# A change to a kernel

A Trainium2 kernel in raw Bass. Each change is traced through the code before it is run; then its result is given, and at the end why.

## The inputs

From the reference program:

~~~python
D_MODEL = 1024
BATCH = 1
SEQ = 512
DEPTH = 1
DEC_BATCH = 8
DEC_SEQ = 4
PAST_LEN = 4096
PAGE_SIZE = 128
D_MIX = D_MODEL
D_POOL = D_MIX // 2
D_CONV = D_MIX - D_POOL
POOL_WINDOWS = (2, 4, 8, 16)
N_POOL_GROUPS = len(POOL_WINDOWS)
POOL_GROUP = D_POOL // N_POOL_GROUPS
POOL_STATE = max(POOL_WINDOWS) - 1
N_CONV_HEADS = 8
CONV_W = 3
CONV_STATE = CONV_W - 1
D_IN = D_POOL + 3 * D_CONV
N_EXPERTS = 32
TOP_K = 4
D_FF = D_MODEL
SWIGLU_LIMIT = 7.0
SWIGLU_ALPHA = 1.702
MOE_BLOCK = 128
EPS = 1e-5
kernel_name = "hybrid_pool_shortconv_moe_adaln_step"
_drawn_inputs = setup_inputs
def setup_inputs(seed: int = 0) -> dict:
    key = jax.random.key(seed)
    ks = jax.random.split(key, 26)
    f32 = jnp.float32
    nrm = lambda k, shape, s: (jax.random.normal(k, shape, f32) * s)
    L = DEPTH
    return {
        "x_prompt": nrm(ks[0], (BATCH, SEQ, D_MODEL), 1.0),
        "x_sample": nrm(ks[1], (DEC_BATCH, DEC_SEQ, D_MODEL), 1.0),
        "state_pool": nrm(ks[2], (L, DEC_BATCH, POOL_STATE, D_POOL), 1.0),
        "state_conv": nrm(ks[3], (L, DEC_BATCH, CONV_STATE, D_CONV), 1.0),
        "c_prompt": nrm(ks[4], (BATCH, D_MODEL), 1.0),
        "c_sample": nrm(ks[5], (DEC_BATCH, D_MODEL), 1.0),
        "norm1": 1.0 + nrm(ks[6], (L, D_MODEL), 0.02),
        "norm2": 1.0 + nrm(ks[7], (L, D_MODEL), 0.02),
        "w_ada": nrm(ks[8], (L, D_MODEL, 6 * D_MODEL), 0.5 * D_MODEL ** -0.5),
        "b_ada": nrm(ks[9], (L, 6 * D_MODEL), 0.02),
        "w_in": nrm(ks[10], (L, D_MODEL, D_IN), D_MODEL ** -0.5),
        "w_pool": nrm(ks[11], (L, N_POOL_GROUPS, POOL_GROUP, POOL_GROUP), POOL_GROUP ** -0.5),
        "pool_scale": 1.0 + nrm(ks[12], (L, D_POOL), 0.1),
        "w_conv": nrm(ks[13], (L, CONV_W, D_CONV), CONV_W ** -0.5),
        "w_out": nrm(ks[14], (L, D_MIX, D_MODEL), D_MIX ** -0.5),
        "w_router": nrm(ks[15], (L, D_MODEL, N_EXPERTS), D_MODEL ** -0.5),
        "b_router": nrm(ks[16], (L, N_EXPERTS), 0.01),
        "w_gate": nrm(ks[17], (L, N_EXPERTS, D_MODEL, D_FF), D_MODEL ** -0.5),
        "b_gate": nrm(ks[18], (L, N_EXPERTS, D_FF), 0.02),
        "w_up": nrm(ks[19], (L, N_EXPERTS, D_MODEL, D_FF), D_MODEL ** -0.5),
        "b_up": nrm(ks[20], (L, N_EXPERTS, D_FF), 0.02),
        "w_down": nrm(ks[21], (L, N_EXPERTS, D_FF, D_MODEL), D_FF ** -0.5),
        "b_down": nrm(ks[22], (L, N_EXPERTS, D_MODEL), 0.02),
        "final_norm": 1.0 + nrm(ks[23], (D_MODEL,), 0.02),
    }
def setup_inputs(seed=0):
    import zlib
    import numpy as np
    out = dict(_drawn_inputs(seed))
    spreads = {}
    factors = {'norm2': 3.49,
     'b_router': 5.018,
     'b_gate': 8.0,
     'b_up': 8.0,
     'b_down': 28.159,
     'final_norm': 8.446}
    for name, (base, spread) in spreads.items():
        noise = np.random.default_rng([zlib.crc32(name.encode()), seed]).standard_normal(out[name].shape)
        drawn = base * np.exp(spread * noise) if base else spread * noise
        out[name] = __import__('jax').numpy.asarray(drawn.astype(out[name].dtype))
    for name, factor in factors.items():
        out[name] = (out[name] * factor).astype(out[name].dtype)
    return out
~~~

## The kernel

This version passes the check below. Parts that the changes do not touch are left out, as marked.

~~~python
import math
from contextlib import ExitStack
import concourse.bass as bass
from concourse import mybir
ALU = mybir.AluOpType
ACT = mybir.ActivationFunctionType
AX = mybir.AxisListType
F32 = mybir.dt.float32
F32R = mybir.dt.float32r
BF16 = mybir.dt.bfloat16
I32 = mybir.dt.int32
U32 = mybir.dt.uint32
P = 128
D = 1024
KT = D // P
SEQ = 512
DEC_B, DEC_T = 8, 4
NS = DEC_B * DEC_T
PT = SEQ // P
TT = PT + 1
NTOK = SEQ + NS
NC = 1 + DEC_B
# ... lines 23 to 27 left out
E = 32
TOPK = 4
# ... lines 30 to 32 left out
HALF = 512
CW = 256
# ... lines 35 to 38 left out
SLOTS = 6
KC = 2
MCH = KT // KC
SLOT_F = KC * D
XSLOTS = 12
TB = 32
SB = 3
CAP = SB * TB
MAX_OV = TOPK * NTOK // (CAP + 1)
Q = 4
QW = D // Q
PARTS = 6
SH1, SC1, G1, SH2, SC2, G2 = range(PARTS)
CPAD = P // Q
# ... lines 53 to 66 stand in the diff
    with top:
        def sem(name):
            return top.enter_context(nc.semaphore(name))
        def keep(name, shape, dt=F32):
            return top.enter_context(nc.sbuf_tensor(name, shape, dt))
        psum = top.enter_context(nc.psum_tensor("acc", [P, 8, HALF], F32))
        acc_g, acc_u, acc_y, tp = [psum[:, 2 * i:2 * i + 2, :] for i in range(4)]
        ring_a = keep("raw", [P, SLOTS * SLOT_F])
# ... lines 75 to 77 left out
        def slots(n, count=1):
            ring_, s = slot_of[n]
            return ring_[:, s * SLOT_F:(s + count) * SLOT_F]
        x_sb = keep("x_sb", [P, TT, D])
        mod_g2 = keep("mod_g2", [P, QW])
        bcol = keep("bcol", [P, 3, KT, E])
        ident = keep("ident", [P, P])
# ... lines 85 to 89 left out
        q_col = keep("q_col", [P, 1])
# ... lines 91 to 97 left out
        entry = keep("entry", [P, TT, TOPK, 4])
        gate_d = keep("gate_d", [P, TT, E])
        spill_row = keep("spill_row", [P, SB])
# ... lines 101 to 104 left out
        sel_p = keep("sel_p", [P, Q, P])
# ... lines 106 to 108 left out
        eps_c = keep("eps_c", [P, 1])
# ... lines 110 to 112 left out
        def sb(name, shape, dt=F32):
            return part.enter_context(nc.sbuf_tensor(name, shape, dt))
# ... lines 115 to 222 left out
        state_stored = sem("state_stored")
        state_sent = sem("state_sent")
# ... lines 225 to 228 left out
        rows_zeroed = sem("rows_zeroed")
# ... lines 230 to 243 left out
        at = {key: n for n, key in enumerate(order)}
# ... lines 245 to 277 left out
        def norm_rows(t):
            return P if t < PT else NS
# ... lines 280 to 318 left out
            def step(ins):
                step.n += 1
                ins.then_inc(pool_step, 1)
                pool.wait_ge(pool_step, step.n)
# ... lines 323 to 402 left out
        def _(act):
# ... lines 404 to 473 left out
            def leave(f, dst, dst_s):
# ... lines 475 to 477 left out
                act.activation(dst_s, z_sample[f % 2], ACT.Copy).then_inc(z_evac, 1)
            def by_seq(t_):
                return t_.rearrange("p (s t) -> p s t", t=DEC_T)
# ... lines 481 to 487 stand in the diff
            for g in range(GR):
                leave(GR + g, gate_c[:, g, 0:SEQ], by_seq(gate_c[:, g, SEQ:NTOK]))
# ... lines 490 to 495 left out
            for g in range(GR):
                act.activation(mix_t[g][:, SEQ:NTOK], tp[:, 0, g * NS:(g + 1) * NS], ACT.Identity,
                               scale=par[:, g:g + 1]).then_inc(pm_ready, 1)
# ... lines 499 to 541 left out
            def step(ins):
                step.n += 1
                ins.then_inc(dve_step, 1)
                dve.wait_ge(dve_step, step.n)
# ... lines 546 to 902 left out
        NCH = 3 * MCH
        TOTAL = E * NCH
        def pos(i, c):
            if isinstance(i, int) and i == 0:
                return c
            if isinstance(i, int) and i == E:
                return NCH * E - MCH + c - 2 * MCH
            return i * NCH + (c - MCH)
# ... lines 911 to 917 left out
        with ExitStack() as experts:
            def sb(name, shape, dt=F32):
                return experts.enter_context(nc.sbuf_tensor(name, shape, dt))
# ... lines 921 to 923 left out
            at_ = sb("at", [P, SB, KT, TB])
            g_sb = sb("g_sb", [P, SB, CW])
            u_sb = sb("u_sb", [P, SB, CW])
            a_sb = sb("a_sb", [P, SB, CW])
            s_sb = a_sb
            y_sb = sb("y_sb", [P, SB, CW])
# ... lines 930 to 932 left out
            bias_d = sb("bias_d", [P, CW])
            table = sb("table", [P, SB, E, 4])
# ... lines 935 to 940 left out
            pos_i = sb("pos_i", [P, TT, TOPK], U32)
            gates = sb("gates", [P, TT, TOPK])
# ... lines 943 to 950 stand in the diff
            made = picked[0][:, :, :].rearrange("p k d -> p (k d)")
# ... lines 952 to 954 left out
            fin_ss = sb("fin_ss", [P, TT])
            fin_rstd = sb("fin_rstd", [P, TT])
            warm = sb("warm", [P, 1])
            mm_done = sem("mm_done")
# ... lines 959 to 969 left out
# ... lines 970 to 981 stand in the diff
            fin_sqrt = sem("fin_sqrt")
            out_ready = sem("out_ready")
            out_stored = sem("out_stored")
# ... lines 985 to 993 left out
            act_ready = sem("act_ready")
            at_ready = sem("at_ready")
            y_added = sem("y_added")
            y_scaled = sem("y_scaled")
            y_idx_ready = sem("y_idx_ready")
            rows_filled = sem("rows_filled")
            y_stored = sem("y_stored")
            def flat(t):
                return t.rearrange("p b n -> p (b n)")
            gu_ps = [psum[:, b, :] for b in range(SB)]
            g_ps, u_ps = psum[:, 0:SB, 0:CW], psum[:, 0:SB, CW:2 * CW]
            y_ps, y_ps_last = psum[:, SB:2 * SB, 0:CW], g_ps
            g2_s_ps = psum[:, SB, 0:QW]
# ... lines 1007 to 1013 stand in the diff
            def ht_of(e):
                return ht_second if isinstance(e, int) and e == 1 else ht
            def at_e(t, e):
# ... lines 1017 to 1028 stand in the diff
            row_rank = sb("ov_row_rank", [P, 1])
            past_end = sb("ov_past_end", [P, 1])
            ov_chain = sem("ov_chain")
            ov_cleared = sem("ov_cleared")
            ov_member_ready = sem("ov_member_ready")
# ... lines 1034 to 1040 stand in the diff
            ov_bias_in = sem("ov_bias_in")
# ... lines 1042 to 1044 left out
            ov_act_tp = sem("ov_act_tp")
# ... lines 1046 to 1067 stand in the diff
                sp.wait_ge(h2_stored[0], 16 * ((TT + 1) // 2))
                sp.wait_ge(h2_stored[1], 16 * (TT // 2))
                sp.dma_start(fn_bc[:, :], final_norm.partition_broadcast(P)).then_inc(fn_loaded, 16)
# ... lines 1071 to 1078 left out
                with sp.Fori(2, E) as i:
                    for c in range(0, NCH, 2):
# ... lines 1081 to 1086 stand in the diff
                        sp.dma_start(ov_bias[:, m, :], b[0][bass.ds(e, 1), :].to_broadcast([P, D])).then_inc(ov_bias_in, 16)
# ... lines 1088 to 1108 stand in the diff
                pool.wait_ge(h2_stored[0], 16 * ((TT + 1) // 2))
# ... lines 1110 to 1112 left out
                def gather(e):
# ... lines 1114 to 1119 left out
                    for b in range(SB):
                        pool.indirect_dma_start(rows[:, b, :], None, h2_quarter,
# ... lines 1122 to 1128 stand in the diff
                    for b in range(SB):
# ... lines 1130 to 1144 stand in the diff
                    if not (isinstance(i, int) and i < 2):
                        scatter(i - 2)
# ... lines 1147 to 1150 left out
                for t in range(TT):
                    r = norm_rows(t)
                    for k in range(TOPK):
                        pool.indirect_dma_start(table_dram, bass.IndirectOffsetOnAxis(ap=pos_i[0:r, t, k:k + 1], axis=0),
# ... lines 1155 to 1168 stand in the diff
                    pool.wait_ge(ov_id, j + 1)
                    pool.nop(nofuse=True)
# ... lines 1171 to 1194 stand in the diff
                                   bias=q_col[:, 0:1]).then_inc(y_idx_ready, 1)
                def sigmoid(e):
# ... lines 1197 to 1199 left out
                    act.activation(s_sb[:, :, :], g_sb[:, :, :], ACT.Sigmoid, scale=ALPHA).then_inc(sig_done, 1)
                def step(i):
# ... lines 1202 to 1221 stand in the diff
                step(0)
                act.wait_ge(table_filled, 16 * TT * TOPK)
                for q in range(Q):
                    act.dma_start(table[q * TB:(q + 1) * TB, :, :, :].rearrange("s b e c -> s (b e c)"),
                                  table_dram.rearrange("(s j) c -> s (j c)", s=TB)).then_inc(table_loaded, 16)
                step(1)
                act.wait_ge(table_loaded, 16 * Q)
# ... lines 1229 to 1246 stand in the diff
                    act.wait_ge(ov_g_clipped, j + 1)
                    act.activation(ov_s, ov_g, ACT.Sigmoid, scale=ALPHA).then_inc(ov_sig, 1)
                    act.wait_ge(ov_act_tp, j + 1)
# ... lines 1250 to 1267 stand in the diff
                    chain.n += 1
                    ins.then_inc(route_step, 1)
                    dve.wait_ge(route_step, chain.n)
# ... lines 1271 to 1293 left out
                def turn_act(e):
                    dve.wait_ge(act_ready, e + 1)
                    if isinstance(e, int) and e == E - 1:
                        dve.transpose(ht[:, :, :, :], turned(a_sb)).then_inc(at_ready, 1)
                        return
# ... lines 1299 to 1325 stand in the diff
                    dve.wait_ge(bias_gu_ready, 2 * e + 1)
                    if not (isinstance(e, int) and e == 0):
# ... lines 1328 to 1330 left out
                def down_bias(e):
# ... lines 1332 to 1334 left out
                    if not (isinstance(e, int) and e == 0):
                        dve.wait_ge(y_added, e)
                    dve.transpose(bias_d[:, :], spread_d[:, :, :].rearrange("p j s -> p (j s)")).then_inc(bias_d_ready, 1)
                def plus(m):
                    return bias_gu[:, m:m + 1, :].to_broadcast([P, SB, CW])
# ... lines 1340 to 1359 stand in the diff
                    dve.wait_ge(g_read, i + 1)
                    dve.tensor_scalar(g_sb[:, :, :], g_sb[:, :, :], LIMIT, None, ALU.min).then_inc(g_clipped, 1)
                    dve.tensor_tensor(u_sb[:, :, :], u_ps, plus(1), ALU.add).then_inc(u_read, 1)
                    dve.wait_ge(u_read, i + 1)
                    dve.tensor_scalar(u_sb[:, :, :], u_sb[:, :, :], LIMIT, -LIMIT, ALU.min, ALU.max)\
                        .then_inc(glu_done, 1)
                    dve.wait_ge(sig_done, i + 1)
                    dve.tensor_tensor(g_sb[:, :, :], g_sb[:, :, :], s_sb[:, :, :], ALU.mult).then_inc(glu_done, 1)
                    dve.wait_ge(glu_done, 2 * i + 2)
                    if not first:
                        dve.wait_ge(at_ready, i)
                    dve.scalar_tensor_tensor(out=a_sb[:, :, :], in0=u_sb[:, :, :], scalar=1.0, in1=g_sb[:, :, :],
                                             op0=ALU.add, op1=ALU.mult).then_inc(act_ready, 1)
                    if not first and not last:
                        turn_rows(i + 1)
                    if not last:
                        gate_up_bias(i + 1)
# ... lines 1377 to 1383 stand in the diff
                chain(dve.scalar_tensor_tensor(out=rank_m[:, :, :], in0=rank_ps, scalar=1.0, in1=mask_bf[:, :, :],
# ... lines 1385 to 1402 left out
                chain(dve.tensor_copy(pos_i[:, :, :], pos_f[:, :, :]))
# ... lines 1404 to 1411 stand in the diff
                ids(1)
# ... lines 1413 to 1419 stand in the diff
                    chain(dve.scalar_tensor_tensor(out=nb[:, :], in0=cnt[:, :], scalar=float(CAP + k * P), in1=nb[:, :],
# ... lines 1421 to 1439 left out
                with dve.Fori(3, E - 1) as i:
# ... lines 1441 to 1453 stand in the diff
                        nonlocal k
                        k += 1
                        ins.then_inc(ov_chain, 1)
                        dve.wait_ge(ov_chain, CHAIN * j + k)
# ... lines 1458 to 1473 left out
                    link(dve.tensor_reduce(four[:, :], ov_y_ps[:, 0:2], AX.X, ALU.add))
# ... lines 1475 to 1480 stand in the diff
                    dve.tensor_scalar(ov_g, ov_g, LIMIT, None, ALU.min).then_inc(ov_g_clipped, 1)
                    dve.wait_ge(ov_mm, NCH * j + 2 * MCH)
# ... lines 1483 to 1485 left out
                    dve.tensor_tensor(ov_g, ov_g, ov_s, ALU.mult).then_inc(ov_act_ready, 1)
                    dve.wait_ge(ov_act_ready, 2 * j + 1)
                    dve.scalar_tensor_tensor(out=ov_u, in0=ov_u, scalar=1.0, in1=ov_g,
# ... lines 1489 to 1520 stand in the diff
                    pe.wait_ge(member_ready, e + 1)
# ... lines 1522 to 1548 left out
                def down(i):
# ... lines 1550 to 1556 left out
                    out_, x = (y_ps_last, ht) if last else (y_ps, at_)
                    for c in range(2 * MCH, NCH, 2):
# ... lines 1559 to 1567 left out
                        mm.then_inc(mm_done, 2)
# ... lines 1569 to 1576 stand in the diff
                mm.then_inc(g2_spread, 1)
# ... lines 1578 to 1585 left out
                def body(j):
# ... lines 1587 to 1596 left out
                    for c in range(NCH):
                        m = c // MCH
                        out_, x = (ov_g_ps, ov_u_ps, ov_y_ps)[m], (ov_ht, ov_ht, ov_at)[m]
# ... lines 1600 to 1609 left out
                        for kk in range(KC):
                            k = (c % MCH) * KC + kk
                            for h in range(2):
# ... lines 1613 to 1620 stand in the diff
_OUTS = [(1, SEQ, D), (DEC_B, DEC_T, D), (1, 1, PAST, DP), (1, 1, CPAST, DP),
# ... lines 1622 to 1638 left out
~~~

## The check

Each version is built for the chip and then run in the instruction-level simulator with its race detector on. The run must end, and the outputs must be finite and agree with the reference within bounds. A version can fail by a data race, a semaphore race, a deadlock, NaN or inf, wrong values, a read of memory that it has not written, or a refusal by the build. The simulator fills memory that was never written with NaN and refuses most reads of bytes that still belong to an earlier tile.

## Change 1, to the kernel above

~~~diff
--- before.py
+++ after.py
@@ -53,14 +53,13 @@
 ROWS = TOPK * NTOK
 SKIP = 1 << 20
 EXTRA = -(-(NTOK - CAP) // P)
-LATE = 3
+LATE = 2
 def hybrid_step(nc, x_prompt, x_sample, state_pool, state_conv, c_prompt, c_sample, norm1, norm2,
                 w_ada, b_ada, w_in, w_pool, pool_scale, w_conv, w_out, w_router, b_router,
                 w_gate, b_gate, w_up, b_up, w_down, b_down, final_norm,
                 y_prompt, y_sample, new_pool_prompt, new_conv_prompt, new_pool_sample, new_conv_sample):
     h2_dram = nc.dram_tensor("h2_rows", (NTOK, D), F32).ap()
     y_dram = nc.dram_tensor("expert_rows", (ROWS, D), F32).ap()
-    late_dram = nc.dram_tensor("late_rows", (NTOK + SB * P // Q, D), F32).ap()
     mod_dram = nc.dram_tensor("mod_rows", (3, NS + 1, D), F32).ap()
     table_dram = nc.dram_tensor("slot_table", (TB * SB * E, 4), F32).ap()
     top = ExitStack()
@@ -481,7 +480,7 @@
             for g in range(GR):
                 leave(g, uext[:, g, PAST:PAST + SEQ], uext_s[:, g, :, PAST:PAST + DEC_T])
             act.wait_ge(pool_step, POOL_STEPS)
-            for dram in (y_dram, late_dram):
+            for dram in (y_dram,):
                 rows_ = dram.rearrange("(p r) n -> p r n", p=P)
                 act.dma_start(rows_, zeros[:, :].unsqueeze(1).to_broadcast([P, rows_.shape[1], D]))\
                     .then_inc(rows_zeroed, 16)
@@ -943,8 +942,8 @@
             e_sum = sb("e_sum", [P, TT])
             nb = sb("nb", [P, E])
             ov_incl = sb("ov_incl", [P, E])
-            late_idx = [sb(f"late_idx{i}", [P, SB], U32) for i in range(LATE)]
-            g2_bc = sb("g2_bc", [P, D])
+            g2_q = sb("g2_q", [P, CW])
+            weight = sb("weight", [P, SB, CW])
             g2_bc_s = sb("g2_bc_s", [NS, D])
             fn_bc = sb("fn_bc", [P, D])
             picked.insert(0, sb("picked0", [P, TOPK, D]))
@@ -970,12 +969,15 @@
             g2_copied = sem("g2_copied")
             ov_listed = sem("ov_listed")
             fn_loaded = sem("fn_loaded")
-            picked_in = [sem(f"picked_in{b}") for b in range(2)]
+            picked_in = [sem(f"picked_in{t}") for t in range(TT)]
             sum_step = sem("sum_step")
             x_added = sem("x_added")
-            late_in = [sem(f"late_in{t}") for t in range(TT)]
-            late_step = sem("late_step")
-            late_set = sem("late_set")
+            weight_ready = sem("weight_ready")
+            numbered = sem("numbered")
+            oh_ready = sem("oh_ready")
+            rows_summed = sem("rows_summed")
+            tile_done = sem("tile_done")
+            s_weighted = sem("s_weighted")
             x2_ready = sem("x2_ready")
             fin_set = sem("fin_set")
             fin_sq = sem("fin_sq")
@@ -1007,7 +1009,6 @@
             id_ps = acc_y[:, 1, 0:2 * SB].rearrange("p (b i) -> p b i", i=2)
             h2_quarter = h2_dram.rearrange("r (q n) -> (r q) n", n=CW)
             y_quarter = y_dram.rearrange("r (q n) -> (r q) n", n=CW)
-            late_quarter = late_dram.rearrange("r (q n) -> (r q) n", n=CW)
             def turned(t):
                 return t[:, :, :].rearrange("p b (i k) -> p b k i", k=KT)
             ht_second = y_sb[:, :, :].rearrange("p b (k s) -> p b k s", s=TB)
@@ -1017,12 +1018,13 @@
                 return t[:, :, e:e + 1] if isinstance(e, int) else t[:, :, bass.ds(e, 1)]
             LOADS = DENSE_CH // SLOTS
             ov_rows, ov_ht, ov_at, ov_g = [picked[0][:, j, :] for j in range(TOPK)]
-            ov_s, ov_u, ov_y, ov_late = [picked[1][:, j, :] for j in range(TOPK)]
+            ov_s, ov_u, ov_y, ov_add = [picked[1][:, j, :] for j in range(TOPK)]
             ov_bias = ring_b[:, 0:3 * D].rearrange("p (m d) -> p m d", m=3)
             ov_member = sb("ov_member", [P, TT, P], BF16)
             held = sb("ov_held", [P, TT, 5], BF16)
             rest = sb("ov_rest", [P, TT, 1])
             ov_row_id = sb("ov_row_id", [P, 1], U32)
+            ov_tok = sb("ov_tok", [P, 1])
             four = sb("ov_four", [P, 1])
             ov_gate = sb("ov_gate", [P, 1])
             rel = sb("ov_rel", [P, TT, 1])
@@ -1034,7 +1036,10 @@
             ov_id_mm = sem("ov_id_mm")
             ov_id = sem("ov_id")
             ov_gathered = sem("ov_gathered")
-            ov_late_in = sem("ov_late_in")
+            ov_oh = sem("ov_oh")
+            ov_g2_mm = sem("ov_g2_mm")
+            ov_g2 = sem("ov_g2")
+            ov_tile = sem("ov_tile")
             ov_row_tp = sem("ov_row_tp")
             ov_ht_ready = sem("ov_ht_ready")
             ov_mm = sem("ov_mm")
@@ -1046,22 +1051,31 @@
             ov_at_ready = sem("ov_at_ready")
             ov_added = sem("ov_added")
             ov_weighted = sem("ov_weighted")
-            ov_summed = sem("ov_summed")
+            ov_scaled = sem("ov_scaled")
+            ov_x = sem("ov_x")
             ov_done = sem("ov_done")
             tp_flat, ov_g_ps, ov_u_ps, ov_y_ps = [flat(t[:, :, :]) for t in (tp, acc_g, acc_u, acc_y)]
-            def blocks(eng, body):
+            def blocks(eng, body, again):
                 eng.wait_ge(ov_listed, 1)
                 n = eng.value_load(n_ov_i[0:1, 0:1], min_val=0, max_val=MAX_OV)
                 with eng.If(n > 0):
+                    eng.wait_ge(out_stored, 16 * TT)
                     with eng.Fori(0, MAX_OV) as j:
                         with eng.If(j < n):
                             body(j)
-                            eng.wait_ge(ov_done, 16 * j + 16)
+                            eng.wait_ge(ov_done, j + 1)
                             eng.nop(nofuse=True)
-            late = [picked[t // TOPK][:, t % TOPK, :] for t in range(TT)]
-            square_out = picked[1][:, TOPK - 1, :]
-            def g2_of(t):
-                return (g2_bc if t < PT else g2_bc_s)[0:norm_rows(t), :]
+                    again()
+            picked_at = [picked[0], picked[1], slots(0, 2).rearrange("p (k d) -> p k d", k=TOPK), picked[0], picked[1]]
+            beside = slots(2, 2)
+            tokno = beside[:, 0:NTOK]
+            oh = beside[:, NTOK:NTOK + LATE * SB * NTOK].rearrange("p (e b n) -> p e b n", e=LATE, b=SB)
+            y_at = [y_sb, u_sb]
+            tile_ps = [psum[:, 4 * i:4 * i + 4, 0:CW] for i in range(2)]
+            out_at = [ring_a[:, t * D:(t + 1) * D] for t in range(TT)]
+            square_out = ring_a[:, TT * D:(TT + 1) * D]
+            def by_quarter(v):
+                return v.rearrange("p (q n) -> p q n", q=Q)
             @block.sync
             def _(sp):
                 sp.wait_ge(rank_done, 1)
@@ -1081,6 +1095,24 @@
                         load(i, c)
                 for c in range(2 * MCH, NCH, 2):
                     load(E, c)
+                sp.wait_ge(y_stored, 16 * SB * (E - LATE))
+                for t in range(TT):
+                    r = norm_rows(t)
+                    if t == 1:
+                        sp.wait_ge(state_stored, 16 * (2 + DEC_B))
+                        sp.wait_ge(state_sent, 16 * (1 + DEC_T))
+                    if t == 2:
+                        sp.wait_ge(mm_done, pos(E - 1, 2 * MCH - 1) + 1)
+                    if t >= 3:
+                        sp.wait_ge(tile_done, t - 2)
+                    sp.dma_start(picked_at[t][0:r, :, :].rearrange("p k d -> p (k d)"),
+                                 y_dram[TOPK * P * t:TOPK * (P * t + r), :].rearrange("(p k) d -> p (k d)", k=TOPK))\
+                        .then_inc(picked_in[t], 16)
+                def results(n):
+                    for t in range(TT):
+                        sp.wait_ge(out_ready, n * TT + t + 1)
+                        dst = y_prompt[0, t * P:(t + 1) * P, :] if t < PT else y_sample.rearrange("b t d -> (b t) d")
+                        sp.dma_start(dst, out_at[t][0:norm_rows(t), :]).then_inc(out_stored, 16)
                 def body(j):
                     e = sp.value_load(ov_expert_i[0:1, bass.ds(j, 1)], min_val=0, max_val=E - 1)
                     for m, b in enumerate((b_gate, b_up, b_down)):
@@ -1088,21 +1120,14 @@
                     for c in range(NCH):
                         if c >= SLOTS:
                             sp.wait_ge(ov_mm, NCH * j + (c - SLOTS + 1))
-                        else:
-                            sp.wait_ge(mm_done, TOTAL)
                         sp.dma_start(raw[c % SLOTS][:, :].rearrange("p (k n) -> p k n", k=KC),
                                      expert_src_plain("gud"[c // MCH], e, c % MCH)).then_inc(raw_loaded[c % SLOTS], 16)
-                sp.wait_ge(x_added, TT)
-                sp.wait_ge(y_stored, 16 * SB * E)
-                blocks(sp, body)
-                for t in range(TT):
-                    r = norm_rows(t)
-                    sp.dma_start(late[t][0:r, :], late_dram[t * P:t * P + r, :]).then_inc(late_in[t], 16)
-                for t in range(TT):
-                    sp.wait_ge(out_ready, t + 1)
-                    dst = y_prompt[0, t * P:(t + 1) * P, :] if t < PT else y_sample.rearrange("b t d -> (b t) d")
-                    sp.dma_start(dst, late[t][0:norm_rows(t), :]).then_inc(out_stored, 16)
+                def again():
+                    results(1)
+                    sp.wait_ge(out_stored, 16 * TT * 2)
+                results(0)
                 sp.wait_ge(out_stored, 16 * TT)
+                blocks(sp, body, again)
             @block.gpsimd
             def _(pool):
                 pool.wait_ge(rank_done, 1)
@@ -1122,7 +1147,7 @@
                                                 bass.IndirectOffsetOnAxis(ap=idx[:, b:b + 1], axis=0),
                                                 bounds_check=Q * NTOK - 1, oob_is_err=False).then_inc(row_gathered, 16)
                 def scatter(e):
-                    pool.wait_ge(y_scaled, SB * (e + 1))
+                    pool.wait_ge(y_scaled, e + 1)
                     pool.wait_ge(y_idx_ready, e + 1)
                     if not isinstance(e, int):
                         pool.nop(nofuse=True)
@@ -1130,15 +1155,6 @@
                         pool.indirect_dma_start(y_quarter, bass.IndirectOffsetOnAxis(ap=y_idx[:, b:b + 1], axis=0),
                                                 y_sb[:, b, :], None, bounds_check=Q * ROWS - 1, oob_is_err=False)\
                             .then_inc(y_stored, 16)
-                def add_late(e):
-                    pool.wait_ge(late_set, LATE)
-                    pool.wait_ge(y_scaled, SB * (e + 1))
-                    pool.wait_ge(y_stored, 16 * SB * e)
-                    for b in range(SB):
-                        pool.indirect_dma_start(late_quarter,
-                                                bass.IndirectOffsetOnAxis(ap=late_idx[e - E + LATE][:, b:b + 1], axis=0),
-                                                y_sb[:, b, :], None, bounds_check=Q * NTOK + SB * P - 1, oob_is_err=True,
-                                                compute_op=ALU.add).then_inc(y_stored, 16)
                 def step(i):
                     if not (isinstance(i, int) and i == E - 1):
                         gather(i + 1)
@@ -1155,14 +1171,14 @@
                                                 entry[0:r, t, k, :], None, bounds_check=TB * SB * E - 1,
                                                 oob_is_err=False).then_inc(table_filled, 16)
                 step(1)
-                pool.wait_ge(rows_zeroed, 32)
+                pool.wait_ge(rows_zeroed, 16)
                 step(2)
                 with pool.Fori(3, E - 1) as i:
                     step(i)
-                for e in range(E - LATE, E):
-                    add_late(e)
-                pool.wait_ge(x_added, TT)
-                pool.wait_ge(y_stored, 16 * SB * E)
+                step(E - 1)
+                pool.wait_ge(mm_done, pos(E - 1, 2 * MCH - 1) + 1)
+                pool.iota(tokno, pattern=[[Q, NTOK]], base=0, channel_multiplier=0,
+                          allow_small_or_imprecise_dtypes=True).then_inc(numbered, 1)
                 def body(j):
                     pool.memset(ov_rows, 0.0).then_inc(ov_cleared, 1)
                     pool.wait_ge(ov_cleared, j + 1)
@@ -1171,24 +1187,11 @@
                     pool.indirect_dma_start(ov_rows, None, h2_dram,
                                             bass.IndirectOffsetOnAxis(ap=ov_row_id[:, 0:1], axis=0),
                                             bounds_check=NTOK - 1, oob_is_err=False).then_inc(ov_gathered, 16)
-                    pool.indirect_dma_start(ov_late, None, late_dram,
-                                            bass.IndirectOffsetOnAxis(ap=ov_row_id[:, 0:1], axis=0),
-                                            bounds_check=NTOK - 1, oob_is_err=False).then_inc(ov_late_in, 16)
-                    pool.wait_ge(ov_summed, j + 1)
-                    pool.nop(nofuse=True)
-                    pool.indirect_dma_start(late_dram, bass.IndirectOffsetOnAxis(ap=ov_row_id[:, 0:1], axis=0),
-                                            ov_y, None, bounds_check=NTOK - 1, oob_is_err=False)\
-                        .then_inc(ov_done, 16)
-                blocks(pool, body)
+                blocks(pool, body, lambda: None)
             @block.scalar
             def _(act):
                 def y_out(e):
                     act.wait_ge(y_added, e + 1)
-                    for b in range(SB):
-                        gate = table[:, b, e:e + 1, 2] if isinstance(e, int) else table[:, b, bass.ds(e, 1), 2]
-                        act.activation(y_sb[:, b, :], y_sb[:, b, :], ACT.Copy, scale=gate).then_inc(y_scaled, 1)
-                    if isinstance(e, int) and e >= E - LATE:
-                        return
                     if not (isinstance(e, int) and e == 0):
                         act.wait_ge(y_stored, 16 * SB * e)
                     act.activation(y_idx[:, :].unsqueeze(2), at_e(table[:, :, :, 1], e), ACT.Identity,
@@ -1202,20 +1205,10 @@
                     if not (isinstance(i, int) and i < 2):
                         y_out(i - 2)
                     sigmoid(i)
-                def fetch(t):
-                    r = norm_rows(t)
-                    if t == 1:
-                        act.wait_ge(state_stored, 16 * (2 + DEC_B))
-                        act.wait_ge(state_sent, 16 * (1 + DEC_T))
-                    if t >= 2:
-                        act.wait_ge(x_added, t - 1)
-                    act.dma_start(picked[t % 2][0:r, :, :].rearrange("p k d -> p (k d)"),
-                                  y_dram[TOPK * P * t:TOPK * (P * t + r), :].rearrange("(p k) d -> p (k d)", k=TOPK))\
-                        .then_inc(picked_in[t % 2], 16)
                 act.wait_ge(shifted, 1)
                 act.activation(gates[:, :, :], gates[:, :, :], ACT.Exp).then_inc(exp_done, 1)
                 act.wait_ge(g2_spread, 2)
-                act.activation(g2_bc[:, :], flat(tp[:, :, :]), ACT.Copy).then_inc(g2_copied, 1)
+                act.activation(g2_q[:, :], tp[:, 0, 0:CW], ACT.Copy).then_inc(g2_copied, 1)
                 for q in range(Q):
                     act.activation(g2_bc_s[:, q * QW:(q + 1) * QW], g2_s_ps[q * NS:(q + 1) * NS, :], ACT.Copy)\
                         .then_inc(g2_copied, 1)
@@ -1229,18 +1222,22 @@
                 step(2)
                 with act.Fori(3, E - 1) as i:
                     step(i)
-                act.wait_ge(y_stored, 16 * SB * (E - LATE))
-                fetch(0)
-                fetch(1)
                 y_out(E - 3)
-                fetch(2)
-                fetch(3)
                 sigmoid(E - 1)
-                fetch(PT)
-                y_out(E - 2)
                 act.wait_ge(fin_set, 2)
+                act.wait_ge(act_ready, E)
                 act.activation(warm[:, :], warm[:, :], ACT.Sqrt).then_inc(warmed, 1)
-                y_out(E - 1)
+                def squares(n):
+                    for t in range(TT):
+                        r, k = norm_rows(t), n * TT + t
+                        act.wait_ge(x2_ready, t + 1)
+                        if k:
+                            act.wait_ge(fin_sq, k)
+                        act.activation(square_out[0:r, :], x_sb[0:r, t, :], ACT.Square,
+                                       accum_out=fin_ss[0:r, t:t + 1]).then_inc(fin_sq, 1)
+                        act.wait_ge(fin_sq, k + 1)
+                        act.activation(fin_ss[0:r, t:t + 1], fin_ss[0:r, t:t + 1], ACT.Sqrt, bias=eps_c[0:r, 0:1],
+                                       scale=1.0 / D).then_inc(fin_sqrt, 1)
                 def body(j):
                     act.wait_ge(ov_row_tp, j + 1)
                     act.activation(ov_ht, tp_flat, ACT.Copy).then_inc(ov_ht_ready, 1)
@@ -1250,18 +1247,10 @@
                     act.activation(ov_at, tp_flat, ACT.Copy).then_inc(ov_at_ready, 1)
                     act.wait_ge(ov_added, j + 1)
                     act.activation(ov_y, ov_y, ACT.Copy, scale=ov_gate[:, 0:1]).then_inc(ov_weighted, 1)
-                act.wait_ge(x_added, TT)
-                blocks(act, body)
-                for t in range(TT):
-                    r = norm_rows(t)
-                    act.wait_ge(x2_ready, t + 1)
-                    if t:
-                        act.wait_ge(fin_sq, t)
-                    act.activation(square_out[0:r, :], x_sb[0:r, t, :], ACT.Square,
-                                   accum_out=fin_ss[0:r, t:t + 1]).then_inc(fin_sq, 1)
-                    act.wait_ge(fin_sq, t + 1)
-                    act.activation(fin_ss[0:r, t:t + 1], fin_ss[0:r, t:t + 1], ACT.Sqrt, bias=eps_c[0:r, 0:1],
-                                   scale=1.0 / D).then_inc(fin_sqrt, 1)
+                    act.wait_ge(ov_g2_mm, j + 1)
+                    act.activation(ov_g, tp_flat, ACT.Copy).then_inc(ov_g2, 1)
+                squares(0)
+                blocks(act, body, lambda: squares(1))
             @block.vector
             def _(dve):
                 def chain(ins):
@@ -1299,27 +1288,48 @@
                     if not (isinstance(e, int) and e == 0):
                         dve.wait_ge(mm_done, pos(e, NCH - 1) + 1)
                     dve.transpose(at_[:, :, :, :], turned(a_sb)).then_inc(at_ready, 1)
+                def weigh(e):
+                    if isinstance(e, int) and e == 0:
+                        dve.wait_ge(g2_copied, 1)
+                    else:
+                        dve.wait_ge(y_scaled, e)
+                    for b in range(SB):
+                        in_prompt, in_sample = [table[:, b, e:e + 1, f] if isinstance(e, int) else
+                                                table[:, b, bass.ds(e, 1), f] for f in (3, 2)]
+                        dve.tensor_scalar(weight[:, b, :], g2_q[:, :], in_prompt, in_sample, ALU.mult, ALU.add)\
+                            .then_inc(weight_ready, 1)
                 def y_add(e, done):
+                    last = isinstance(e, int) and e == E - 1
                     dve.wait_ge(mm_done, done)
                     dve.wait_ge(bias_d_ready, 2 * (e + 1))
-                    if not (isinstance(e, int) and e == 0):
+                    if not (isinstance(e, int) and e == 0) and not last:
                         dve.wait_ge(y_stored, 16 * SB * e)
-                    y = y_ps_last if isinstance(e, int) and e == E - 1 else y_ps
-                    dve.tensor_tensor(y_sb[:, :, :], y, bias_d[:, :].unsqueeze(1).to_broadcast([P, SB, CW]), ALU.add)\
+                    y, out_ = (y_ps_last, y_at[1]) if last else (y_ps, y_sb)
+                    dve.tensor_tensor(out_[:, :, :], y, bias_d[:, :].unsqueeze(1).to_broadcast([P, SB, CW]), ALU.add)\
                         .then_inc(y_added, 1)
-                def add_rows(t):
+                    dve.wait_ge(y_added, e + 1)
+                    dve.wait_ge(weight_ready, SB * (e + 1))
+                    dve.tensor_tensor(out_[:, :, :], out_[:, :, :], weight[:, :, :], ALU.mult).then_inc(y_scaled, 1)
+                def which_token(n):
+                    for b in range(SB):
+                        dve.tensor_scalar(oh[:, n, b, :], tokno, table[:, b, E - LATE + n, 0:1], None, ALU.is_equal)\
+                            .then_inc(oh_ready, 1)
+                def sum_rows(t):
+                    rows_ = picked_at[t][0:norm_rows(t), :, :]
+                    dve.wait_ge(picked_in[t], 16)
+                    dve.tensor_tensor(rows_[:, 0:2, :], rows_[:, 0:2, :], rows_[:, 2:4, :], ALU.add).then_inc(sum_step, 1)
+                    dve.wait_ge(sum_step, t + 1)
+                    dve.tensor_tensor(rows_[:, 0, :], rows_[:, 0, :], rows_[:, 1, :], ALU.add).then_inc(rows_summed, 1)
+                def add_tile(t):
                     r = norm_rows(t)
-                    rows_ = picked[t % 2][0:r, :, :]
-                    dve.wait_ge(picked_in[t % 2], 16 * (t // 2 + 1))
-                    if t == 0:
-                        dve.wait_ge(g2_copied, 2)
-                    dve.tensor_tensor(rows_[:, 0:2, :], rows_[:, 0:2, :], rows_[:, 2:4, :], ALU.add).then_inc(sum_step, 1)
-                    dve.wait_ge(sum_step, 3 * t + 1)
-                    dve.tensor_tensor(rows_[:, 0, :], rows_[:, 0, :], rows_[:, 1, :], ALU.add).then_inc(sum_step, 1)
-                    dve.wait_ge(sum_step, 3 * t + 2)
-                    dve.tensor_tensor(rows_[:, 0, :], rows_[:, 0, :], g2_of(t), ALU.mult).then_inc(sum_step, 1)
-                    dve.wait_ge(sum_step, 3 * t + 3)
-                    dve.tensor_tensor(x_sb[0:r, t, :], x_sb[0:r, t, :], rows_[:, 0, :], ALU.add).then_inc(x_added, 1)
+                    dve.wait_ge(tile_done, t + 1)
+                    x, add = by_quarter(x_sb[0:r, t, :]), tile_ps[t % 2][0:r, :, :]
+                    if t == PT:
+                        v = by_quarter(picked_at[t][0:r, 1, :])
+                        dve.tensor_tensor(v, add, by_quarter(g2_bc_s[:, :]), ALU.mult).then_inc(s_weighted, 1)
+                        dve.wait_ge(s_weighted, 1)
+                        add = v
+                    dve.tensor_tensor(x, x, add, ALU.add).then_inc(x2_ready, 1)
                 def gate_up_bias(e):
                     col = bcol[:, 0:2, :, e:e + 1] if isinstance(e, int) else bcol[:, 0:2, :, bass.ds(e, 1)]
                     dve.tensor_copy(spread_gu[:, :, :, :], col.to_broadcast([P, 2, KT, TB])).then_inc(bias_gu_ready, 1)
@@ -1340,20 +1350,14 @@
                 def step(i):
                     first = isinstance(i, int) and i == 0
                     last = isinstance(i, int) and i == E - 1
+                    if not (isinstance(i, int) and i < 2):
+                        weigh(i - 2)
                     if not first:
                         turn_act(i - 1)
                     if not first and not last:
                         ids_next(i + 1)
-                    if isinstance(i, int) and i == 1:
-                        for n in range(LATE):
-                            e = E - LATE + n
-                            dve.scalar_tensor_tensor(out=late_idx[n][:, :], in0=table[:, :, e, 0], scalar=q_col[:, 0:1],
-                                                     in1=spill_row[:, :], op0=ALU.add, op1=ALU.min).then_inc(late_set, 1)
                     if not (isinstance(i, int) and i < 2):
                         y_add(i - 2, pos(i, 0))
-                    if last:
-                        add_rows(0)
-                        add_rows(1)
                     dve.wait_ge(mm_done, pos(i, 2 * MCH - 1) + 1)
                     dve.wait_ge(bias_gu_ready, 2 * i + 2)
                     dve.tensor_tensor(g_sb[:, :, :], g_ps, plus(0), ALU.add).then_inc(g_read, 1)
@@ -1377,7 +1381,7 @@
                     if not first:
                         down_bias(i - 1)
                 dve.wait_ge(rank_done, 1)
-                dve.wait_ge(rows_zeroed, 32)
+                dve.wait_ge(rows_zeroed, 16)
                 dve.wait_ge(table_blank, 16)
                 dve.tensor_tensor(gates[:, :, :], top_v[:, :, 0:TOPK], top_v[:, :, 0:1].to_broadcast([P, TT, TOPK]),
                                   ALU.subtract).then_inc(shifted, 1)
@@ -1404,8 +1408,10 @@
                 dve.wait_ge(exp_done, 1)
                 chain(dve.tensor_reduce(e_sum[:, :], gates[:, :, :], AX.X, ALU.add))
                 chain(dve.reciprocal(e_sum[:, :], e_sum[:, :]))
-                chain(dve.tensor_tensor(entry[:, :, :, 2], gates[:, :, :],
+                chain(dve.tensor_tensor(gates[:, :, :], gates[:, :, :],
                                         e_sum[:, :].unsqueeze(2).to_broadcast([P, TT, TOPK]), ALU.mult))
+                chain(dve.tensor_copy(entry[:, 0:PT, :, 3], gates[:, 0:PT, :]))
+                chain(dve.tensor_copy(entry[:, PT, :, 2], gates[:, PT, :]))
                 dve.sem_inc(entries_ready, 1)
                 turn_rows(0)
                 gate_up_bias(0)
@@ -1413,7 +1419,7 @@
                 turn_rows(1)
                 by_expert = pick[:, :, :, :].rearrange("p t k e -> p t e k")
                 chain(dve.tensor_tensor(pick[:, :, :, :], onehot[:, :, :, :],
-                                        entry[:, :, :, 2:3].to_broadcast([P, TT, TOPK, E]), ALU.mult))
+                                        gates[:, :, :].unsqueeze(3).to_broadcast([P, TT, TOPK, E]), ALU.mult))
                 chain(dve.tensor_reduce(gate_d[:, :, :], by_expert, AX.X, ALU.add))
                 chain(dve.tensor_scalar(nb[:, :], cnt[:, :], float(CAP), None, ALU.is_gt))
                 for k in range(1, EXTRA):
@@ -1441,13 +1447,39 @@
                     step(i)
                 step(E - 1)
                 turn_act(E - 1)
-                add_rows(2)
+                dve.wait_ge(numbered, 1)
+                which_token(0)
+                which_token(1)
+                weigh(E - 2)
                 y_add(E - 2, NCH * E - MCH)
                 down_bias(E - 1)
-                add_rows(3)
+                weigh(E - 1)
+                sum_rows(0)
                 y_add(E - 1, TOTAL)
-                add_rows(4)
-                CHAIN = 14
+                def finish(n, t):
+                    r, k = norm_rows(t), n * TT + t
+                    dve.wait_ge(fin_sqrt, k + 1)
+                    dve.reciprocal(fin_rstd[0:r, t:t + 1], fin_ss[0:r, t:t + 1]).then_inc(fin_set, 1)
+                    dve.wait_ge(fin_set, 3 + k)
+                    if k == 0:
+                        dve.wait_ge(fn_loaded, 16)
+                    dve.scalar_tensor_tensor(out=out_at[t][0:r, :], in0=x_sb[0:r, t, :], scalar=fin_rstd[0:r, t:t + 1],
+                                             in1=fn_bc[0:r, :], op0=ALU.mult, op1=ALU.mult).then_inc(out_ready, 1)
+                sum_rows(1)
+                add_tile(0)
+                sum_rows(2)
+                add_tile(1)
+                finish(0, 0)
+                sum_rows(3)
+                add_tile(2)
+                finish(0, 1)
+                sum_rows(PT)
+                add_tile(3)
+                finish(0, 2)
+                add_tile(PT)
+                finish(0, 3)
+                finish(0, PT)
+                CHAIN = 15
                 def body(j):
                     k = 0
                     def link(ins):
@@ -1475,6 +1507,8 @@
                     link(dve.tensor_reduce(ov_gate[:, :], ov_y_ps[:, 2:5], AX.X, ALU.add))
                     dve.scalar_tensor_tensor(out=ov_row_id[:, :], in0=four[:, :], scalar=1.0 / Q, in1=past_end[:, :],
                                              op0=ALU.mult, op1=ALU.add).then_inc(ov_id, 1)
+                    link(dve.tensor_tensor(ov_tok[:, :], four[:, :], past_end[:, :], ALU.add))
+                    dve.tensor_scalar(oh[:, 0, 0, :], tokno, ov_tok[:, 0:1], None, ALU.is_equal).then_inc(ov_oh, 1)
                     dve.wait_ge(ov_bias_in, 48 * j + 48)
                     dve.wait_ge(ov_mm, NCH * j + MCH)
                     link(dve.tensor_tensor(ov_g, ov_g_ps, ov_bias[:, 0, :], ALU.add))
@@ -1489,32 +1523,23 @@
                                              op0=ALU.add, op1=ALU.mult).then_inc(ov_act_ready, 1)
                     dve.wait_ge(ov_mm, NCH * j + NCH)
                     dve.tensor_tensor(ov_y, ov_y_ps, ov_bias[:, 2, :], ALU.add).then_inc(ov_added, 1)
-                    dve.wait_ge(ov_weighted, j + 1)
-                    dve.wait_ge(ov_late_in, 16 * j + 16)
-                    dve.tensor_tensor(ov_y, ov_y, ov_late, ALU.add).then_inc(ov_summed, 1)
+                    dve.wait_ge(ov_g2, j + 1)
+                    for t in range(TT):
+                        r = norm_rows(t)
+                        g2 = (ov_g if t < PT else g2_bc_s)[0:r, :]
+                        dve.wait_ge(ov_tile, TT * j + t + 1)
+                        if t:
+                            dve.wait_ge(ov_x, TT * j + t)
+                        dve.tensor_tensor(ov_add[0:r, :], (ov_g_ps, ov_u_ps)[t % 2][0:r, :], g2, ALU.mult).then_inc(ov_scaled, 1)
+                        dve.wait_ge(ov_scaled, TT * j + t + 1)
+                        dve.tensor_tensor(x_sb[0:r, t, :], x_sb[0:r, t, :], ov_add[0:r, :], ALU.add).then_inc(ov_x, 1)
+                    dve.wait_ge(ov_x, TT * j + TT)
+                    dve.sem_inc(ov_done, 1)
                     assert k == CHAIN, k
-                blocks(dve, body)
-                def last_rows(t):
-                    r = norm_rows(t)
-                    z = late[t][0:r, :]
-                    dve.wait_ge(late_in[t], 16)
-                    dve.tensor_tensor(z, z, g2_of(t), ALU.mult).then_inc(late_step, 1)
-                    dve.wait_ge(late_step, t + 1)
-                    dve.tensor_tensor(x_sb[0:r, t, :], x_sb[0:r, t, :], z, ALU.add).then_inc(x2_ready, 1)
-                def finish(t):
-                    r = norm_rows(t)
-                    dve.wait_ge(fin_sqrt, t + 1)
-                    dve.reciprocal(fin_rstd[0:r, t:t + 1], fin_ss[0:r, t:t + 1]).then_inc(fin_set, 1)
-                    dve.wait_ge(fin_set, 3 + t)
-                    if t == 0:
-                        dve.wait_ge(fn_loaded, 16)
-                    dve.scalar_tensor_tensor(out=late[t][0:r, :], in0=x_sb[0:r, t, :], scalar=fin_rstd[0:r, t:t + 1],
-                                             in1=fn_bc[0:r, :], op0=ALU.mult, op1=ALU.mult).then_inc(out_ready, 1)
-                for t in range(TT):
-                    last_rows(t)
-                    if t:
-                        finish(t - 1)
-                finish(TT - 1)
+                def again():
+                    for t in range(TT):
+                        finish(1, t)
+                blocks(dve, body, again)
             @block.tensor
             def _(pe):
                 def row_ids(e):
@@ -1569,8 +1594,7 @@
                 row_ids(0)
                 row_ids(1)
                 for q in range(Q):
-                    mm = pe.matmul(tp[:, q // 2, (q % 2) * QW:(q % 2 + 1) * QW], sel_p[:, q, :], mod_g2[:, :],
-                                   start=True, stop=True)
+                    mm = pe.matmul(tp[q * TB:(q + 1) * TB, 0, 0:CW], sel_p[:, q, 0:TB], mod_g2[:, :], start=True, stop=True)
                 mm.then_inc(g2_spread, 1)
                 for q in range(Q):
                     mm = pe.matmul(g2_s_ps[q * NS:(q + 1) * NS, :], sel_s[:, q, :], mod_g2[:, :], start=True, stop=True)
@@ -1613,8 +1637,45 @@
                                 mm = pe.matmul(out_[:, h * HALF:(h + 1) * HALF], x[:, k * P:(k + 1) * P],
                                                w[:, kk, h, :], start=(k == 0), stop=(k == KT - 1))
                         mm.then_inc(ov_mm, 1)
-                pe.wait_ge(y_added, E)
-                blocks(pe, body)
+                    for q in range(Q):
+                        mm = pe.matmul(tp[:, q // 2, (q % 2) * QW:(q % 2 + 1) * QW], sel_p[:, q, :], mod_g2[:, :],
+                                       start=True, stop=True)
+                    mm.then_inc(ov_g2_mm, 1)
+                    pe.wait_ge(ov_weighted, j + 1)
+                    pe.wait_ge(ov_oh, j + 1)
+                    for t in range(TT):
+                        r = norm_rows(t)
+                        if t >= 2:
+                            pe.wait_ge(ov_scaled, TT * j + t - 1)
+                        for h in range(2):
+                            mm = pe.matmul((ov_g_ps, ov_u_ps)[t % 2][0:r, h * HALF:(h + 1) * HALF], oh[:, 0, 0, t * P:t * P + r],
+                                           ov_y[:, h * HALF:(h + 1) * HALF], start=True, stop=True)
+                        mm.then_inc(ov_tile, 1)
+                def last_experts(t):
+                    r = norm_rows(t)
+                    if t >= 2:
+                        pe.wait_ge(x2_ready, t - 1)
+                    for n in range(LATE):
+                        for b in range(SB):
+                            for q in range(Q):
+                                lo_, hi_ = q * TB, (q + 1) * TB
+                                pe.matmul(tile_ps[t % 2][0:r, q, :], oh[lo_:hi_, n, b, t * P:t * P + r],
+                                          y_at[n][lo_:hi_, b, :], start=(n == 0 and b == 0), stop=False)
+                def other_experts(t):
+                    r = norm_rows(t)
+                    pe.wait_ge(rows_summed, t + 1)
+                    for q in range(Q):
+                        mm = pe.matmul(tile_ps[t % 2][0:r, q, :], ident[0:r, 0:r],
+                                       picked_at[t][0:r, 0, q * CW:(q + 1) * CW], start=False, stop=True)
+                    mm.then_inc(tile_done, 1)
+                pe.wait_ge(oh_ready, LATE * SB)
+                pe.wait_ge(y_scaled, E)
+                last_experts(0)
+                for t in range(TT):
+                    if t + 1 < TT:
+                        last_experts(t + 1)
+                    other_experts(t)
+                blocks(pe, body, lambda: None)
 _INS = ["x_prompt", "x_sample", "state_pool", "state_conv", "c_prompt", "c_sample", "norm1", "norm2",
         "w_ada", "b_ada", "w_in", "w_pool", "pool_scale", "w_conv", "w_out", "w_router", "b_router",
         "w_gate", "b_gate", "w_up", "b_up", "w_down", "b_down", "final_norm"]
~~~

### Trace

1. The diff, in order.
- `LATE` 3→2, and `late_dram` goes. The zeroing loop covers only `y_dram`, so `rows_zeroed` ends at 16.
- `late_idx` and `g2_bc` go; `g2_q` and `weight` arrive. `picked_in` becomes one semaphore per tile. New semaphores: `weight_ready`, `numbered`, `oh_ready`, `rows_summed`, `tile_done`, `s_weighted`, and `ov_oh`, `ov_g2_mm`, `ov_g2`, `ov_tile`, `ov_scaled`, `ov_x`.
- `blocks` gains a wait on `out_stored` and an `again`. New views are `picked_at`, `tokno`, `oh`, `y_at`, `tile_ps`, `out_at` and `square_out`.
- sync loads the picked tiles, stores results, then runs overflow and stores again.
- gpsimd drops `add_late`, runs `step(E - 1)` and an `iota`.
- scalar drops the gate scaling and the fetches; `squares` is split out.
- vector gets `weigh`, `which_token`, `sum_rows`, `add_tile`, `finish(n, t)`, and gates in entry field 2 or 3.
- tensor gets the 32-row g2 spread, the overflow tiles, `last_experts` and `other_experts`.

2. Zeroing. Both printed waits become `rows_zeroed, 16`, matching one DMA. `y_dram` has 2176 rows, 17 per partition. Rows of experts 30 and 31 are never scattered and stay zero, so summing them adds nothing.

3. Gate and g2. `tp[q * TB:(q + 1) * TB, 0, 0:CW]` puts g2 quarter q on partitions 32q..32q+31 by four column tiles of bank 6. The Trainium skill's PSUM page clears the bits per bank and quadrant, so the four starts do not harm each other. `weight = g2_q * field3 + field2`: prompt gates go to field 3 and sample gates to field 2. Are the other halves zero? No printed line writes them. The scatter already moved field 3 in the passing kernel, but the initialisation of `entry` is left out, so this stays a residual risk.

4. `weight` reuse. `weigh(e)` waits `y_scaled, e`, reached after `y_add(e-1)` has read `weight`. `y_add(e)` waits `weight_ready, SB * (e + 1)`: 3 for e=0, 48 for e=15, 96 for e=31. `weigh(0)` runs in step 2 with `g2_copied, 1`, the first ACT copy. Table arrival must come through step 1's `ids_next`, whose body is left out; the removed `late_idx` read also sat after it. `y_scaled` now has one increment per expert, and `scatter(e)` waits e+1. Counts agree.

5. End of the experts. gpsimd's `step(31)` scatters expert 29, needing `y_scaled` 30 and `y_idx_ready` 30. DVE step 31 runs `y_add(29)` and ACT runs `y_out(E - 3)` before `sigmoid(31)`. `y_add(30)` waits `y_stored` 16·3·30=1440, all scatters. Could writing `u_sb` in `y_add(31)` hit a reader? The activation reading it increments `act_ready`, and `turn_act(E - 1)` waits that at 32. It closes.

6. Ring views. `pos(31,7)+1` = 376, so chunks 376..383 remain. If the rotation is XSLOTS=12, they take slots 4..11, and slots 0..3 are free when SP loads `picked_at[2]` and gpsimd writes `tokno`. The extent is 4096+544+3264=7904, below 8192. Does `out_at` (ring_a, 0..5119) or `square_out` (5120..6143) overlap `oh`? Only if slots 0..3 lie in ring_a; `slot_of` is left out. Overflow loads all of `raw` while `tokno` must survive, and `blocks` waits for the stores out of ring_a, both consistent with slots 0..3 in ring_b. Nothing printed shows an overlap.

7. PSUM of the tile sums. `tile_ps[0]` is banks 0..3, `tile_ps[1]` banks 4..7. PE waits `y_scaled, E`, which follows the DVE reads of banks 0..5. In `last_experts`, row tile q writes bank q of its half, so different 32-row tiles use different banks, as the skill's tensor page on tiling and its PSUM page demand. `start` occurs once per bank, at n=0, b=0; later matmuls add. `other_experts` adds `ident` times the summed rows, and matmuls finish in order. Field 0 indexes quarter rows and `tokno` is Q·i, so `is_equal` selects the token.

8. Tile schedule. PE order is L0, L1, O0, L2, O1, L3, O2, L4, O3, O4. L2 waits `x2_ready` 1, from `add_tile(0)`, which needs `tile_done` 1 from O0, already issued. L3 waits 2, L4 waits 3, each behind O1 and O2. `picked_in[3]` needs `tile_done` 1 and `picked_in[4]` needs 2; `sum_rows(3)` and `sum_rows(PT)` follow `add_tile(1)` and `add_tile(2)`. No cycle. For the sample tile, `v` is row slot 1, no longer read after `rows_summed`, and has its own wait before the add.

9. Final norm. `fin_sq` and `fin_sqrt` reach 5 after n=0; `finish` waits `fin_set` 3+k. `square_out` and `out_at` are written only after `x2_ready`, hence after all expert matmuls if ring_a held chunks. `results(0)` waits 1..5.

10. Overflow. `out_stored` 80 frees ring_a and `x_sb` before any body, replacing the `mm_done, TOTAL` and `x_added` waits. The added `link` makes CHAIN 15. `ov_tok` uses `four + past_end`; the wait in `link` precedes its read. ACT overwrites `ov_g` after `ov_added`, itself later than the product reading it. Tiles alternate between banks 0-1 and 2-3; tile 2 waits `ov_scaled` 5j+1, after the read of tile 0. `ov_done` follows `ov_x` 5j+5, so the next block and `squares(1)` see finished rows. The stale `x2_ready` wait there is harmless for that reason.

11. Space. Removing `g2_bc` frees 4096 bytes per partition; `g2_q` (1024) and `weight` (3072) take exactly that. `late_idx` (36) leaves and `ov_tok` (4) comes. Printed semaphores rise by 6 net; the total is not formable here.

12. Weighing. No definite fault follows. The riskiest accesses are the PE reads of `oh` beside `square_out`, closed for the shown lines only by slots 0..3 lying outside ring_a, and `entry`'s zero halves. The riskiest printed reuse, banks 0..3 for tile 2, closes at `pe.wait_ge(x2_ready, t - 1)`. The forecast is a pass, with uncertainty from the left-out initialisation and ring map.

Verdict before the run: it passes the check (chance of passing: 72 in 100).

### Result

The version failed with a data race.

~~~text
PsumBankConflict: PSUM bank conflict (core 0): PE WRITE(acc) and the earlier PE WRITE(acc) both use PSUM bank 1, partitions 0-31, and nothing orders them: the earlier instruction is PE instruction #7131 and engine PE is only synchronized with PE instructions through #7109. PSUM collision: two Tensor Engine matmuls from different row tiles (stationary operands at SBUF partitions 32 and 0, tiling mode 32x32) write the same PSUM bank quadrant (partitions 0-31 and 0-31) without ordering. The PE array runs different row tiles of one tiling mode concurrently; on trn2 this is NRT error 1004 (PSUM_COLLISION) at 4 or more fp32 columns per matmul and silently wrong sums at 1-2 columns.
Prior Instruction I-3824 :  PE Matmult out=[dt.float32@acc_set+512:[[4096, 32], [1, 256]]] in=[dt.float32@u_sb_set+25088:[[768, 32], [1, 256]], dt.float32@raw_b_set+401088:[[12288, 32], [1, 32]]] start_tensor_calc=False stop_tensor_calc=False tile_size=(32, 32) tile_position=(32, 0) 
Current Instruction I-3834 :  PE Matmult out=[dt.float32@acc_set+512:[[4096, 32], [1, 256]]] in=[dt.float32@picked1_set+256:[[4096, 32], [1, 256]], dt.float32@ident_set:[[128, 32], [1, 32]]] start_tensor_calc=False stop_tensor_calc=True tile_size=(32, 32) tile_position=(0, 0) 
~~~

## Trying a fix

The message names two matmuls of the sample tile, t = PT. I-3824, PE instruction #7131, is the 22nd of the 24 in `last_experts(PT)` after #7109, the last matmul of `other_experts(2)`: n=1, b=2, q=1, row tile 32, bank 1. I-3834 is `other_experts(PT)` at q=1; with r = NS = 32, `ident[0:r, 0:r]` makes it 32x32 at row tile 0, same bank and quadrant. The new `rows_summed` wait reaches back only to `tile_done` 3, so queue order alone separates them; q=2 and q=3 match. Prompt tiles have r = 128, so their identity matmul is not in the 32-row tiling mode. The sample tile needs a completion wait. The last matmul of `other_experts(PT - 1)` follows `last_experts(PT)` and raises `tile_done` to PT, so one wait there covers every bank.

~~~diff
--- before.py
+++ after.py
@@ -1665,4 +1665,6 @@
                     r = norm_rows(t)
                     pe.wait_ge(rows_summed, t + 1)
+                    if t == PT:
+                        pe.wait_ge(tile_done, PT)
                     for q in range(Q):
                         mm = pe.matmul(tile_ps[t % 2][0:r, q, :], ident[0:r, 0:r],
~~~

`tile_done` reaches 4 only when the last matmul of tile 3 completes, and matmuls complete in program order, so all row tiles of `last_experts(PT)` are done. The increment is already issued and depends on nothing later, so no cycle arises; no semaphore or space is added and no count changes. What remains is a second fault hidden behind this one: the left-out zero fields of `entry`, the ring map, or the overflow and final stores, which a stopped run may not have judged. Chance of passing: 82 in 100.

The patched version passed the check.

The run confirms that the 32-row tile's pair is ordered and the check passes, though the patched version was not run on a chip. The patch cures the fault: `tile_done` reaches `PT` on completion of `other_experts(PT - 1)`, which queues behind `last_experts(PT)`. It gives slightly more order than the pair needs, and takes back no part of the change.

## Why change 1 failed

The rule comes from the Trainium skill's PSUM page and from the message: two matmuls from different row tiles of one tiling mode may not write one bank and quadrant at the same time, and software must order them. The skill's tensor page says that matmuls finish in program order, so a wait on a later matmul's increment covers the earlier ones.

Before the change these lines had no such pair: `add_rows` summed the picked rows on the vector engine, and the last experts' rows reached `late_dram` by DMA.

Whether the four full-array matmuls of `other_experts(3)`, which stand between the pair, would keep them apart on a chip was not tried.

The trace in hindsight. Step 7 went wrong. It said "row tile q writes bank q of its half, so different 32-row tiles use different banks", which holds inside `last_experts` only. It then passed `other_experts` with "matmuls finish in order", treating the 32-row identity as if it were the 128-row one. `r = norm_rows(t)`, which gives NS = 32 for t = PT, and `ident[0:r, 0:r]` showed row tile 0 aimed at banks 1 to 3, already written by row tiles 32, 64 and 96.

Step 8 listed the order "L3, O2, L4, O3, O4" without asking what completes L4 before O4. Step 12 named the bank reuse of tile 2 as the riskiest and closed it correctly, but it was not the deciding pair, and its "No definite fault follows" was false. The message also places `oh` in `raw_b`, as step 6 supposed.

To carry over. When matmuls whose operands start at different partitions write one PSUM bank and quadrant, list the row tile and tiling mode of every writer, the short last tile included. Between two different row tiles of one mode, look for a wait that the earlier write's completion precedes; it may be on the increment of a later matmul.
